# A change to a kernel

A Trainium2 kernel in raw Bass. Each change is traced through the code before it is run; then its result is given, and at the end why.

## The inputs

From the reference program:

~~~python
D_MODEL = 1024
BATCH = 1
SEQ = 512
DEPTH = 1
CHUNK = 64
Q_BLOCK = 128
EPS = 1e-6
GLA_HEADS = 4
GLA_DK = D_MODEL // 2 // GLA_HEADS
GLA_DV = D_MODEL // GLA_HEADS
GLA_GATE_RANK = 16
GLA_GATE_TEMP = 16.0
DSA_HEADS = 8
DSA_HEAD_DIM = 128
IDX_HEADS = 8
IDX_DIM = 64
TOPK_MAX = 256
N_GROUPS = 4
EXPERTS_PER_GROUP = 8
N_EXPERTS = N_GROUPS * EXPERTS_PER_GROUP
TOP_K_EXPERTS = 2
EXPERT_HIDDEN = D_MODEL // 2
GLA_QK_W = GLA_HEADS * GLA_DK
GLA_V_W = GLA_HEADS * GLA_DV
DSA_W = DSA_HEADS * DSA_HEAD_DIM
IN_SPLITS = (GLA_QK_W, GLA_QK_W, GLA_V_W, GLA_GATE_RANK, GLA_V_W,
             DSA_W, DSA_W, DSA_W, IDX_HEADS * IDX_DIM, IDX_DIM, IDX_HEADS,
             D_MODEL, D_MODEL)
IN_WIDTH = sum(IN_SPLITS)
kernel_name = "hybrid_gla_dsa_hiermoe_block"
_drawn_inputs = setup_inputs
def setup_inputs(seed: int = 0) -> dict:
    key = jax.random.key(seed)
    ks = jax.random.split(key, 24)
    f32 = jnp.float32
    L, D, F = DEPTH, D_MODEL, EXPERT_HIDDEN
    def nrm(k, shape, scale):
        return jax.random.normal(k, shape, f32) * scale
    return {
        "x": nrm(ks[0], (BATCH, SEQ, D), 1.0),
        "norm1_g": 1.0 + nrm(ks[1], (L, D), 0.05),
        "w_in": nrm(ks[2], (L, D, IN_WIDTH), D ** -0.5),
        "gla_w_a2": nrm(ks[3], (L, GLA_GATE_RANK, GLA_QK_W), GLA_GATE_RANK ** -0.5),
        "gla_b_a": nrm(ks[4], (L, GLA_QK_W), 0.02),
        "gla_norm_g": 1.0 + nrm(ks[5], (L, GLA_DV), 0.05),
        "dsa_q_norm_g": 1.0 + nrm(ks[6], (L, DSA_HEAD_DIM), 0.05),
        "dsa_k_norm_g": 1.0 + nrm(ks[7], (L, DSA_HEAD_DIM), 0.05),
        "idx_k_ln_g": 1.0 + nrm(ks[8], (L, IDX_DIM), 0.05),
        "idx_k_ln_b": nrm(ks[9], (L, IDX_DIM), 0.02),
        "w_branch_gla": nrm(ks[10], (L, GLA_V_W, D), GLA_V_W ** -0.5),
        "w_branch_dsa": nrm(ks[11], (L, DSA_W, D), DSA_W ** -0.5),
        "w_out": nrm(ks[12], (L, D, D), D ** -0.5),
        "norm2_g": 1.0 + nrm(ks[13], (L, D), 0.05),
        "w_router_group": nrm(ks[14], (L, D, N_GROUPS), D ** -0.5),
        "b_router_group": nrm(ks[15], (L, N_GROUPS), 0.01),
        "w_router_expert": nrm(ks[16], (L, D, N_EXPERTS), D ** -0.5),
        "b_router_expert": nrm(ks[17], (L, N_EXPERTS), 0.01),
        "w_exp_gate": nrm(ks[18], (L, N_EXPERTS, D, F), D ** -0.5),
        "w_exp_up": nrm(ks[19], (L, N_EXPERTS, D, F), D ** -0.5),
        "w_exp_down": nrm(ks[20], (L, N_EXPERTS, F, D), F ** -0.5),
    }
def setup_inputs(seed=0):
    import zlib
    import numpy as np
    out = dict(_drawn_inputs(seed))
    spreads = {}
    factors = {'gla_b_a': 5.175,
     'dsa_q_norm_g': 3.841,
     'dsa_k_norm_g': 3.947,
     'idx_k_ln_b': 3.817,
     'b_router_group': 31.508,
     'b_router_expert': 5.509}
    for name, (base, spread) in spreads.items():
        noise = np.random.default_rng([zlib.crc32(name.encode()), seed]).standard_normal(out[name].shape)
        drawn = base * np.exp(spread * noise) if base else spread * noise
        out[name] = __import__('jax').numpy.asarray(drawn.astype(out[name].dtype))
    for name, factor in factors.items():
        out[name] = (out[name] * factor).astype(out[name].dtype)
    return out
~~~

## The kernel

This version passes the check below. Parts that the changes do not touch are left out, as marked.

~~~python
from contextlib import ExitStack
import numpy as np
import concourse.bass as bass
from concourse import mybir
ALU = mybir.AluOpType
ACT = mybir.ActivationFunctionType
F32 = mybir.dt.float32
F32R = mybir.dt.float32r
BF16 = mybir.dt.bfloat16
I32 = mybir.dt.int32
U32 = mybir.dt.uint32
AX = mybir.AxisListType.X
P = 128
# ... lines 14 to 17 left out
TOP_E = 2
SLOTS = 64
NEG = -1.0e30
# ... lines 21 to 25 left out
    def did(self, instruction):
        instruction.then_inc(self.sem, 1)
        self.n += 1
        return self.n
    def settle(self, n=None):
        self.eng.wait_ge(self.sem, self.base + (self.n if n is None else n))
def encoder_block(nc, x, norm1_g, w_in, gla_w_a2, gla_b_a, gla_norm_g, dsa_q_norm_g, dsa_k_norm_g,
# ... lines 33 to 35 left out
    _, S, D = x.shape
    RANK = gla_w_a2.shape[1]
    DK = D // 2 // 4
    DV = gla_norm_g.shape[1]
    GH = D // DV
    HD = dsa_q_norm_g.shape[1]
    H = D // HD
    ID = idx_k_ln_g.shape[1]
    G = w_router_group.shape[2]
    NE = w_router_expert.shape[2]
# ... lines 46 to 49 left out
    T = S // P
    K = D // P
# ... lines 52 to 59 left out
    PAIRS = S * TOP_E
    MORE = (PAIRS - 1) // SLOTS
    ROWS = (NE + MORE) * SLOTS
    FIRST_MORE = NE * SLOTS
    MAX_TILES = S // SLOTS
# ... lines 65 to 72 left out
    row_token = nc.dram_tensor("row_token", (ROWS, 1), I32).ap()
# ... lines 74 to 76 left out
    with ExitStack() as ctx:
        def sem(name):
            return ctx.enter_context(nc.semaphore(name))
        def sb(name, shape, dt=F32):
            return ctx.enter_context(nc.sbuf_tensor(name, shape, dt))
# ... lines 82 to 86 left out
        bank = [ctx.enter_context(nc.psum_tensor(f"bank{i}", [P, 512], F32)) for i in range(8)]
        def piece(i, n=1, words=None, off=0):
            return arena[:, i * PIECE + off:i * PIECE + off + (words or n * PIECE - off)]
        def piece_r(i, words=PIECE, off=0):
# ... lines 91 to 99 left out
        dv = piece(6).rearrange("p (t d) -> p t d", t=T)
        gqT = piece(8, words=2048).rearrange("p (h t) -> p h t", h=GH)
        gk = piece(8, words=2048, off=2048).rearrange("p (t n) -> p t n", t=T)
        gates = [piece(i).rearrange("p (j t) -> p j t", j=K) for i in (5, 8)]
        wout_sb = [piece(i).rearrange("p (k n) -> p k n", k=K) for i in (4, 6)]
        mixT = piece(3).rearrange("p (k t) -> p k t", k=K)
        x_sb = piece(9).rearrange("p (t d) -> p t d", t=T)
        AT, BT = [piece(i).rearrange("p (k t) -> p k t", k=K) for i in (9, 10)]
        AT_lo, BT_lo = [piece_r(i).rearrange("p (k t) -> p k t", k=K) for i in (9, 10)]
        AT_hi, BT_hi = [piece_r(i).rearrange("p (k t) -> p k t", k=K) for i in (0, 7)]
# ... lines 110 to 115 stand in the diff
        SMALL = ID + 32 + IH
        wsm = m2(0, K * SMALL).rearrange("p (k n) -> p k n", k=K)
        wsm_lo = piece_r(11, K * SMALL).rearrange("p (k n) -> p k n", k=K)
        wsm_hi = piece_r(11, K * SMALL, K * SMALL).rearrange("p (k n) -> p k n", k=K)
        ki_raw, ki_cen, ki_sq = m2(832, 512), m2(1344, 512), m2(1856, 512)
        kiT = m2(2368, 512)
        relu = [m2(2880, 512), m2(832, 512)]
        wiT = m2(2880, 512)
        g_abs, g_min, g_log, g_kd = [piece(9, words=512, off=512 * i) for i in range(4)]
        wa2 = piece(9, words=GH * DK, off=2048)
        sq = [m2(0, 512), m2(512, 512)]
        rms = [m2(1024, 512), m2(1536, 512)]
        state = [piece(10, words=1024, off=1024 * i).rearrange("p (h v) -> p h v", h=GH) for i in range(2)]
        oscr = [m2(2816 + DV * i, DV) for i in range(GH)]
        gnorm = m2(3840, DV)
        prob = [m2(512 * i, 512) for i in range(3)]
        probT = [m2(1536 + 512 * i, 512) for i in range(3)]
        zrow = m2(3072, D)
        mtmp = [m2(512 * i, 512) for i in range(2)]
# ... lines 135 to 145 stand in the diff
            both = arena[:, a * PIECE:(b + 1) * PIECE]
            wgu.append((piece(a).rearrange("p (k f) -> p k f", k=K), piece(b).rearrange("p (k f) -> p k f", k=K),
                        both.rearrange("p (q w) -> p q w", w=PIECE)[:, ::(b - a), :].rearrange(
                            "p q (k f) -> p q k f", k=K)))
            wdn.append(piece(c).rearrange("p (k d) -> p k d", k=F // P))
        xg = [arena[:, 9 * PIECE + 1024 * i:9 * PIECE + 1024 * (i + 1)] for i in range(3)]
        hTe = [m2(512 * i, 512).rearrange("p (k s) -> p k s", k=K) for i in range(3)]
        silu_g, hid = m2(1536, 256), m2(1792, 256)
        hidT = m2(2048, 256).rearrange("p (c h s) -> p c h s", c=2, h=2)
        y_sb = [m2(2304 + 512 * i, 512) for i in range(3)]
        yg = [arena[:, 1024 * i:1024 * (i + 1)] for i in range(TOP_E * T)]
        ident = sb("ident", [P, P])
# ... lines 158 to 161 left out
        before = sb("before", [P, P], BF16)
        ones_b = sb("ones_b", [P, P], BF16)
# ... lines 164 to 167 left out
        bias = [bias0] + [sb(f"bias{i}", [P, (i + 1) * P]) for i in range(1, T)]
# ... lines 169 to 184 left out
        brt = sb("brt", [G + NE, 1])
        wr = sb("wr", [P, K, G + NE])
        tokid = sb("tokid", [P, T], I32)
        eio = sb("eio", [P, NE])
        gio = sb("gio", [P, NE])
        tio = sb("tio", [P, MORE])
        lg = sb("lg", [P, T, 8])
        tg = sb("tg", [P, T, G])
        v8 = sb("v8", [P, T, 8])
        i8 = sb("i8", [P, T, 8], U32)
        gid = sb("gid", [P, T])
        gw = sb("gw", [P, T])
        eid = sb("eid", [P, TOP_E, T])
        wt = sb("wt", [P, TOP_E, T])
        mask_b = sb("mask_b", [P, T, NE], BF16)
        rk = sb("rk", [P, TOP_E, T])
        rtmp = sb("rtmp", [P, TOP_E, T])
        isov = sb("isov", [P, TOP_E, T])
        rowf = sb("rowf", [P, TOP_E, T])
# ... lines 204 to 226 stand in the diff
        w_loaded = [sem(f"w_loaded{i}") for i in range(4)]
        wgu_loaded = [sem(f"wgu_loaded{i}") for i in range(3)]
        wdn_loaded = [sem(f"wdn_loaded{i}") for i in range(3)]
        xg_loaded = [sem(f"xg_loaded{i}") for i in range(3)]
        y_stored = [sem(f"y_stored{i}") for i in range(3)]
        yg_loaded = [sem(f"yg_loaded{i}") for i in range(TOP_E * T)]
        h2s_stored = [sem(f"h2s_stored{i}") for i in range(2)]
        B_IQ, B_GQ, B_GK, B_GV, B_GR, B_Q, B_DV, B_SA, B_END = 0, 1, 2, 3, 5, 7, 11, 13, 17
# ... lines 235 to 251 left out
        def _(sp):
            def load_quarter(q, src):
                sp.dma_start(quarter(w_raw, q), src).then_inc(w_loaded[q % 4], 16)
# ... lines 255 to 258 left out
            sp.wait_ge(s["wsm_zeroed"], 1)
            with nc.allow_non_contiguous_dma(reason="a few narrow columns, once"):
# ... lines 261 to 268 left out
                sp.dma_start(brt[0:G, :], b_router_group.rearrange("a p -> p a")).then_inc(small, 16)
# ... lines 270 to 330 left out
        def _(pe):
            mm, tr = nc.tensor.matmul, nc.tensor.transpose
# ... lines 333 to 504 left out
            def attend(u):
# ... lines 506 to 512 left out
                last.then_inc(s["av_done"], 1)
            pe.wait_ge(s["qk_ready"], 2 * H)
            pe.wait_ge(s["AT_ready"], 2 * T)
# ... lines 516 to 530 left out
            with pe.Fori(0, K, 2) as f:
                for j in range(2):
                    pe.wait_ge(s["f_free"], f + (j + 1))
                    for i, (src_hi, src_lo, which) in enumerate(((AT_hi, AT_lo, "AT"), (BT_hi, BT_lo, "BT"))):
                        q = Q_P + 2 * j + i
                        pe.wait_ge(s[which + "_hi_ready"], K)
                        pe.wait_ge(s["whi_ready"], f * 2 + (q + 1))
                        hi, lo = quarter(w_hi, q), quarter(w_lo, q)
                        for w, h in ((hi, src_hi), (hi, src_lo), (lo, src_hi)):
                            if h is src_lo:
                                pe.wait_ge(s[which + "_lo_ready"], K)
                            if w is lo:
                                pe.wait_ge(s["wlo_ready"], f * 2 + (q + 1))
                            for k in range(K):
                                last = mm(bank[2 * j + i][:, :], w[:, k, :], h[:, k, :],
                                          start=(w is hi and h is src_hi and k == 0), stop=(w is lo and k == K - 1))
                    last.then_inc(s["f_ready"], 1)
            def h2_transposes(t):
                pe.wait_ge(s["h2_ready"], t + 1)
                for hf in range(2):
                    if t >= 1:
                        pe.wait_ge(s["h2T_ready"], 2 * (t - 1) + hf + 1)
                    for k in range(4):
# ... lines 554 to 561 stand in the diff
                        pe.wait_ge(s["x2_ready"], 2 * (t - 2) + hf + 1)
                    for k in range(K):
                        last = mm(bank[4 + 2 * (t % 2) + hf][:, :], mixT[:, k, t * P:(t + 1) * P],
                                  wout_sb[hf][:, k, :], start=(k == 0), stop=(k == K - 1))
# ... lines 566 to 590 stand in the diff
                              ident[0:SLOTS, 0:SLOTS])
                last.then_inc(done, 1)
            def gate_up(sl, done):
                for k in range(K):
                    for hf in range(2):
                        last = mm(bank[0][hf * SLOTS:(hf + 1) * SLOTS, :], hTe[sl][:, k, :],
                                  wgu[sl][2][:, :, k, hf * HALF:(hf + 1) * HALF], start=(k == 0), stop=(k == K - 1))
                last.then_inc(done, 1)
            def hidden_transposes(done):
                for c in range(2):
                    last = tr(bank[5][:, c * P:(c + 1) * P], hid[:, c * P:(c + 1) * P], ident[:, :])
                last.then_inc(done, 1)
            def down(sl, done):
# ... lines 604 to 607 left out
                last.then_inc(done, 1)
            def run_expert(e, sl, up_round, has_next=True):
# ... lines 610 to 613 left out
                pe.wait_ge(s["he_ready"], e + 1)
# ... lines 615 to 617 left out
                pe.wait_ge(s["hid_ready"], e + 1)
                hidden_transposes(s["hidT_ps"])
                pe.wait_ge(s["hidT_ready"], e + 1)
# ... lines 621 to 645 left out
        def _(act):
            A = nc.scalar.activation
            act.wait_ge(s["eps_ready"], 1)
            for t in range(T):
                act.wait_ge(x_loaded[t], 16)
                A(xn[:, t, :], x_sb[:, t, :], ACT.Square, scale=float(D) ** -0.5,
                  accum_out=ms[:, t:t + 1]).then_inc(s["ms_ready"], 1)
# ... lines 653 to 657 left out
            done = [0]
# ... lines 659 to 733 left out
            for j in range(2 * H):
# ... lines 735 to 745 left out
                if r == 2:
                    act.wait_ge(s["o_ready"], 2 * t + 2)
                    for h in range(GH):
                        last = A(oscr[h], bank[3 + h // 2][:, (h % 2) * DV:(h % 2 + 1) * DV], ACT.Square,
                                 scale=float(DV) ** -0.5, accum_out=oms[:, t, h:h + 1])
# ... lines 751 to 762 left out
            def gate_tile(n):
                before_tile(N_SA + n)
                act.wait_ge(s["acc_ready"], N_SA + n + 1)
                A(gates[n // K][:, n % K, :], bank[n % 2][:, :], ACT.Exp, scale=-1.0)\
                    .then_inc(acc_free[n % 2], 1)
            def hi_of(dst, src, k, done_):
                A(dst[:, k, :], src[:, k, :], ACT.Copy).then_inc(s[done_], 1)
            first_free = max(u for u in range(UNITS) if gate_tiles(u)) + 1
            for u in range(UNITS + 2):
                if u < UNITS:
                    for n in gate_tiles(u):
                        gate_tile(n)
                    if u >= first_free:
                        act.wait_ge(s["acc_ready"], N_END)
# ... lines 777 to 780 left out
                    act.wait_ge(s["lmax_ready"], u + 1)
                    A(prob[u % 3][:, 0:n], prob[u % 3][:, 0:n], ACT.Exp, bias=nmx[:, u:u + 1],
                      scale=float(HD) ** -0.5, accum_out=psm[:, u:u + 1]).then_inc(s["prob_ready"], 1)
                if u >= 2:
                    v = u - 2
                    n = (v % T + 1) * P
                    act.wait_ge(s["pT_ready"], v + 1)
                    if v >= 3:
                        act.wait_ge(s["av_done"], v - 2)
                    A(probT[v % 3][:, 0:n], bank[4 + v % 2][:, 0:n], ACT.Copy).then_inc(s["pT_evicted"], 1)
                    if v % T == 0 and v >= T:
                        act.wait_ge(s["av_done"], v)
                        h = v // T - 1
                        A(BT[:, h, :], bank[6 + h % 2][:, :], ACT.Copy).then_inc(s["BT_ready"], 1)
                if u >= first_free and u - first_free < H - 2:
                    act.wait_ge(s["BT_ready"], u - first_free + 1)
                    hi_of(BT_hi, BT, u - first_free, "BT_hi_ready")
            act.wait_ge(s["av_done"], UNITS)
            A(BT[:, H - 1, :], bank[6 + (H - 1) % 2][:, :], ACT.Copy).then_inc(s["BT_ready"], 1)
            act.wait_ge(s["BT_ready"], H)
# ... lines 801 to 806 stand in the diff
                    act.wait_ge(h2s_stored[t % 2], 16 * (t // 2))
                    act.wait_ge(s["h2T_ps"], 2 * (t - 2) + 2)
                A(h2s[t % 2], x2[:, t, :], ACT.Square, scale=float(D) ** -0.5,
                  accum_out=ms[:, t:t + 1]).then_inc(s["h2_ms"], 1)
                act.wait_ge(s["h2_ms"], t + 1)
                A(ms[:, t:t + 1], ms[:, t:t + 1], ACT.Sqrt, bias=eps[:, 0:1]).then_inc(s["h2_rs"], 1)
                act.wait_ge(s["h2_ready"], t + 1)
                act.dma_start(h2_rows[t * P:(t + 1) * P, :], h2s[t % 2]).then_inc(h2s_stored[t % 2], 16)
                for hf in range(2):
# ... lines 816 to 824 stand in the diff
            A(wt[:, 1, :], wt[:, 1, :], ACT.Exp).then_inc(s["eexp_out"], 1)
            def store_y(row, sl, done):
                for hf in range(2):
                    act.dma_start(y_rows[bass.ds(row, SLOTS), hf * 512:(hf + 1) * 512],
                                  y_sb[sl][hf * SLOTS:(hf + 1) * SLOTS, :]).then_inc(done, 16)
            def run_expert(e, sl, rounds):
                act.wait_ge(s["gu_ready"], e + 1)
                A(silu_g, bank[0][:, 0:HALF], ACT.Silu).then_inc(s["silu_ready"], 1)
                act.wait_ge(s["hidT_ps"], e + 1)
                A(hidT, bank[5][:, 0:HALF].rearrange("p (c h s) -> p c h s", c=2, h=2), ACT.Copy)\
                    .then_inc(s["hidT_ready"], 1)
                act.wait_ge(s["y_ready"], e + 1)
                act.wait_ge(y_stored[sl], rounds * 32 + 32)
                A(y_sb[sl], bank[1][:, :], ACT.Copy).then_inc(s["act_s"], 1)
                act.wait_ge(s["act_s"], e + (T + 1))
# ... lines 840 to 846 left out
            with act.If(n_more > 0):
                with act.Fori(0, n_more) as t:
                    act.wait_ge(s["m_gu"], t + 1)
                    A(silu_g, bank[0][:, 0:HALF], ACT.Silu).then_inc(s["m_silu"], 1)
                    act.wait_ge(s["m_hT"], t + 1)
                    A(hidT, bank[5][:, 0:HALF].rearrange("p (c h s) -> p c h s", c=2, h=2), ACT.Copy)\
                        .then_inc(s["m_hTs"], 1)
                    act.wait_ge(s["m_y"], t + 2)
                    act.wait_ge(y_stored[2], 32 * (E3 // 3 + 1))
                    act.wait_ge(s["m_st"], t * 32 + 32)
                    A(y_sb[2], bank[1][:, :], ACT.Copy).then_inc(s["act_s"], 1)
                    act.wait_ge(s["act_s"], t + (NE + T + 1))
                    store_y(t * SLOTS + FIRST_MORE, 2, s["m_st"])
            for t in range(T):
                act.wait_ge(s["out_ready"], t + 1)
                act.dma_start(outd[:, t, :], x2[:, t, :]).then_inc(s["out_stored"], 16)
            act.wait_ge(s["out_stored"], 16 * T)
        @block.vector
        def _(dve):
            V = nc.vector
            st = Steps(dve, s["dve_s"])
# ... lines 868 to 874 left out
                V.tensor_scalar(xn[:, t, :], x_sb[:, t, :], rs[:, t:t + 1], None, ALU.mult).then_inc(s["xn_ready"], 1)
            dve.wait_ge(s["small_loaded"], 16 * SMALL_DMAS)
            dve.wait_ge(s["wsm_hi_ready"], 1)
            V.tensor_tensor(wsm_lo, wsm, wsm_hi.bitcast(F32), ALU.subtract).then_inc(s["wsm_lo_ready"], 1)
# ... lines 879 to 884 left out
            V.tensor_copy(ki_raw[0:ID, :], bank[6][0:ID, :]).then_inc(s["ki_evicted"], 1)
# ... lines 886 to 899 left out
            V.tensor_scalar(kiT[0:ID, :], kiT[0:ID, :], lngb[:, 1:2], None, ALU.add).then_inc(s["kiT_ready"], 1)
# ... lines 901 to 944 left out
                V.tensor_tensor(g_log, g_min, g_abs, ALU.subtract).then_inc(s["la_ready"], 1)
                topk_round()
                dve.wait_ge(s["kd_ready"], t + 1)
                V.tensor_tensor(gk[:, t, :], gk[:, t, :], g_kd, ALU.mult).then_inc(s["kdec_ready"], 1)
# ... lines 949 to 962 left out
                V.tensor_tensor(qk[:, j, :], qk[:, j, :], rms[j % 2], ALU.mult).then_inc(s["qk_ready"], 1)
# ... lines 964 to 1009 left out
            for u in range(UNITS + 1):
                if u < UNITS:
                    i = u % T
                    n = (i + 1) * P
                    dve.wait_ge(s["logit_ready"], u + 1)
                    if u >= 3:
                        dve.wait_ge(s["pT_ready"], u - 2)
# ... lines 1017 to 1020 left out
                    V.tensor_scalar(nmx[:, u:u + 1], mxl[:, u:u + 1], -float(HD) ** -0.5, None, ALU.mult)\
                        .then_inc(s["lmax_ready"], 1)
                if u >= 1:
                    v = u - 1
                    n = (v % T + 1) * P
                    dve.wait_ge(s["prob_ready"], v + 1)
                    st.did(V.reciprocal(prc[:, v:v + 1], psm[:, v:v + 1]))
                    st.settle()
                    V.tensor_scalar(prob[v % 3][:, 0:n], prob[v % 3][:, 0:n], prc[:, v:v + 1], None, ALU.mult)\
                        .then_inc(s["probn_ready"], 1)
# ... lines 1031 to 1035 left out
            for i in range(2):
                dve.wait_ge(acc_free[i], N_END // 2)
                dve.wait_ge(s["av_done"], UNITS)
                V.engine_nop().then_inc(s["f_free"], 1)
            sigmoid(0)
            for f in range(K):
                b0 = 2 * (f % 2)
                dve.wait_ge(s["f_ready"], f + 1)
                st.settle()
                st.did(V.tensor_tensor(mixT[:, f, :], bank[b0][:, :], gates[0][:, f, :], ALU.mult))
                V.tensor_tensor(mtmp[f % 2], bank[b0 + 1][:, :], gates[1][:, f, :], ALU.mult)\
                    .then_inc(s["f_free"], 1)
                st.settle()
                dve.wait_ge(s["f_free"], f + 3)
                V.tensor_tensor(mixT[:, f, :], mixT[:, f, :], mtmp[f % 2], ALU.add).then_inc(s["mix_ready"], 1)
                if f + 1 < K:
# ... lines 1052 to 1058 stand in the diff
                                    x2[:, t, hf * BLK:(hf + 1) * BLK], ALU.add).then_inc(s["x2_ready"], 1)
                dve.wait_ge(s["h2_rs"], t + 1)
                st.did(V.reciprocal(rs[:, t:t + 1], ms[:, t:t + 1]))
                st.settle()
# ... lines 1063 to 1108 stand in the diff
            st.did(V.tensor_scalar(wt[:, 0, :], wt[:, 1, :], 1.0, None, ALU.add))
            st.settle()
            st.did(V.tensor_tensor(gw[:, :], gw[:, :], wt[:, 0, :], ALU.mult))
            st.settle()
# ... lines 1113 to 1169 stand in the diff
                dve.wait_ge(s["silu_ready"], e + 1)
                V.tensor_tensor(hid, silu_g, bank[0][:, HALF:F], ALU.mult).then_inc(s["hid_ready"], 1)
                if has_next:
                    dve.wait_ge(s["xg_T"], e + 2)
                    evict_gathered((sl + 1) % 3, s["he_ready"])
            dve.wait_ge(s["xg_T"], 1)
            evict_gathered(0, s["he_ready"])
            with dve.Fori(0, E3 // 3) as r:
# ... lines 1178 to 1181 left out
            dve.wait_ge(s["own_ready"], 1)
            n_more = dve.value_load(own_i[0:1, MORE:MORE + 1], min_val=0, max_val=MORE)
            with dve.If(n_more > 0):
                with dve.Fori(0, n_more) as t:
                    dve.wait_ge(s["m_T"], t + 1)
# ... lines 1187 to 1189 left out
                    last.then_inc(s["m_he"], 1)
                    dve.wait_ge(s["m_silu"], t + 1)
                    V.tensor_tensor(hid, silu_g, bank[0][:, HALF:F], ALU.mult).then_inc(s["m_hid"], 1)
            for t in range(T):
                for k in range(TOP_E):
                    dve.wait_ge(yg_loaded[TOP_E * t + k], 16)
# ... lines 1196 to 1200 left out
                last.then_inc(s["out_ready"], 1)
        @block.gpsimd
        def _(pool):
            Q = nc.gpsimd
            st = Steps(pool, s["pool_s"])
# ... lines 1206 to 1208 left out
            Q.memset(eps[:, :], EPS).then_inc(s["eps_ready"], 1)
            step(Q.memset(gaT[:, :], 1.0))
            Q.memset(wsm[:, :, :], 0.0).then_inc(s["wsm_zeroed"], 1)
# ... lines 1212 to 1230 left out
            Q.memset(bias0[0:CHUNK, CHUNK:P], NEG).then_inc(s["bias_ready"], 1)
# ... lines 1232 to 1238 left out
            pool.engine_nop().then_inc(s["consts_done"], 1)
            def split_lo(first, end):
                for q in range(first, end):
                    pool.wait_ge(s["whi_ready"], q + 1)
                    Q.tensor_tensor(quarter(w_lo, q), quarter(w_raw, q), quarter(w_hi, q).bitcast(F32),
                                    ALU.subtract).then_inc(s["wlo_ready"], 1)
            tab = row_token.rearrange("(p n) a -> p (n a)", p=SLOTS)
            pool.dma_start(tab, no_token[0:SLOTS, :]).then_inc(s["table_zero"], 16)
            with nc.allow_non_contiguous_dma(reason="the routers' columns"):
                pool.dma_start(wr[:, :, G:G + NE], w_router_expert[0].rearrange("(k p) n -> p k n", p=P))\
                    .then_inc(s["wr_loaded"], 16)
            pool.wait_ge(s["xn_ready"], T)
            pool.dma_start(wa2[0:RANK, :], gla_w_a2[0]).then_inc(s["gla_loaded"], 16)
            pool.dma_start(wa2[RANK:RANK + 1, :], gla_b_a).then_inc(s["gla_loaded"], 16)
            pool.dma_start(gnorm[:, :], gla_norm_g[0].partition_broadcast(P)).then_inc(s["gla_loaded"], 16)
            split_lo(0, N_SA)
            pool.wait_ge(s["o_normed"], T)
            step(Q.memset(zrow, 0.0))
            zp = (ROWS - FIRST_MORE) // 8
            pool.dma_start(y_rows[FIRST_MORE:ROWS].rearrange("(p r) d -> p r d", r=8),
                           zrow[0:zp].unsqueeze(1).to_broadcast([zp, 8, D])).then_inc(s["rows_zeroed"], 16)
            split_lo(N_SA, Q_P + 4)
            for src, lo, hi, which in ((AT, AT_lo, AT_hi, "AT"), (BT, BT_lo, BT_hi, "BT")):
                for k in range(K):
                    pool.wait_ge(s[which + "_hi_ready"], k + 1)
                    Q.tensor_tensor(lo[:, k, :], src[:, k, :], hi[:, k, :].bitcast(F32), ALU.subtract)\
                        .then_inc(s[which + "_lo_ready"], 1)
            split_lo(Q_P + 4, Q_END)
            pool.wait_ge(s["mix_ready"], K)
# ... lines 1268 to 1280 stand in the diff
            pool.wait_ge(s["idx_loaded"], 16)
            for i in range(2):
                pool.wait_ge(h2s_stored[i], 16 * (T // 2))
            def gather(sl, tokens, done):
                pool.indirect_dma_start(
# ... lines 1286 to 1292 stand in the diff
                gather(e % 3, idx_all[:, e:e + 1], xg_loaded[e % 3])
            pool.wait_ge(s["own_ready"], 1)
# ... lines 1295 to 1300 stand in the diff
                        pool.wait_ge(s["m_T"], t)
                    pool.dma_start(idx_more[:, :], row_token[FIRST_MORE + t * SLOTS:FIRST_MORE + (t + 1) * SLOTS, :])\
                        .then_inc(s["m_idx"], 16)
                    pool.wait_ge(s["m_idx"], 16 * (t + 1))
                    gather(0, idx_more[:, :], s["m_xg"])
            with pool.If(n_more > 0):
# ... lines 1307 to 1312 stand in the diff
                        out=yg[TOP_E * t + k], out_offset=None, in_=y_rows,
                        in_offset=bass.IndirectOffsetOnAxis(ap=row_i[:, k, t:t + 1], axis=0),
                        bounds_check=ROWS - 1, oob_is_err=False).then_inc(yg_loaded[TOP_E * t + k], 16)
_NAMES = ['x', 'norm1_g', 'w_in', 'gla_w_a2', 'gla_b_a', 'gla_norm_g', 'dsa_q_norm_g', 'dsa_k_norm_g',
          'idx_k_ln_g', 'idx_k_ln_b', 'w_branch_gla', 'w_branch_dsa', 'w_out', 'norm2_g',
          'w_router_group', 'b_router_group', 'w_router_expert', 'b_router_expert',
          'w_exp_gate', 'w_exp_up', 'w_exp_down']
# ... lines 1320 to 1328 left out
    shape = arrays["x_in"].shape
# ... lines 1330 to 1333 left out
~~~

## The check

Each version is built for the chip and then run in the instruction-level simulator with its race detector on. The run must end, and the outputs must be finite and agree with the reference within bounds. A version can fail by a data race, a semaphore race, a deadlock, NaN or inf, wrong values, a read of memory that it has not written, or a refusal by the build. The simulator fills memory that was never written with NaN and refuses most reads of bytes that still belong to an earlier tile.

## Change 1, to the kernel above

~~~diff
--- before.py
+++ after.py
@@ -110,6 +110,7 @@
         h2T = piece(9).rearrange("p (k t) -> p k t", k=K)
         xn = piece(10).rearrange("p (t d) -> p t d", t=T)
         qiT = piece(10).rearrange("p (h t) -> p h t", h=IH)
+        C_RANK, C_COUNT = T * (G + NE), T * (G + NE) + T * NE
         x2 = piece(10).rearrange("p (t d) -> p t d", t=T)
         def m2(off, words):
             return work[:, off:off + words]
@@ -135,11 +136,12 @@
         h2s = [m2(1024 * i, 1024) for i in range(2)]
         g2b = m2(2048, 1024)
         lgT = m2(3072, 512)
-        le = m2(0, T * NE).rearrange("p (t e) -> p t e", t=T)
-        pen = m2(128, T * NE).rearrange("p (t e) -> p t e", t=T)
-        oh = m2(256, TOP_E * T * NE).rearrange("p (k t e) -> p k t e", k=TOP_E, t=T)
-        cnt, more, xinc, mbase = [m2(1024 + NE * i, NE) for i in range(4)]
-        own = m2(512, MORE * NE).rearrange("p (m e) -> p m e", m=MORE)
+        le = m2(3584, T * NE).rearrange("p (t e) -> p t e", t=T)
+        oh = m2(3584 + T * NE, TOP_E * T * NE).rearrange("p (k t e) -> p k t e", k=TOP_E, t=T)
+        pen = m2(3584 + 3 * T * NE, TOP_E * NE).rearrange("p (k e) -> p k e", k=TOP_E)
+        own = piece(9, words=MORE * NE, off=3072).rearrange("p (m e) -> p m e", m=MORE)
+        base_of = piece(9, words=T * NE, off=3072 + MORE * NE).rearrange("p (t e) -> p t e", t=T)
+        cnt, more, xinc, mbase = [piece(9, words=NE, off=3072 + (MORE + T + i) * NE) for i in range(4)]
         slot_pieces = [(0, 5, 8), (1, 7, 6), (2, 3, 4)]
         wgu, wdn = [], []
         for a, b, c in slot_pieces:
@@ -204,23 +206,23 @@
         tabf = sb("tabf", [P, TOP_E, T])
         row_i = sb("row_i", [P, TOP_E, T], I32)
         tab_i = sb("tab_i", [P, TOP_E, T], I32)
+        tab_more = sb("tab_more", [P, TOP_E, T], I32)
         ownf = sb("ownf", [P, MORE + 1])
         own_i = sb("own_i", [P, MORE + 1], I32)
         idx_all = sb("idx_all", [SLOTS, NE], I32)
         idx_more = sb("idx_more", [SLOTS, 1], I32)
-        names = """consts_done eps_ready small_loaded wsm_zeroed ms_ready xn_ready xT_ready hT_hi_ready hT_lo_ready wsm_hi_ready wsm_lo_ready whi_ready wlo_ready AT_hi_ready AT_lo_ready BT_hi_ready BT_lo_ready wout_loaded
-            acc_ready small_ready ki_evicted small_evicted ki_mean_ready ki_cen_ready ki_sq_ready ki_var_ready
-            kiT_ready wi_ps wi_ready qiT_ready idx_logit_ready relu_ready relu_used
-            qk_sq_ready qk_ms_ready qk_rms_ready qk_ready bias_ready
-            gv_ready a_ready a_abs a_exp la_ready suf_ready kd_ready kdec_ready ind_ready decay_ready kv_ready
-            state_ready o_ready oms_ready o_normed oT_ready AT_ready
-            logit_ready lmax_ready prob_ready probn_ready pT_ready pT_evicted av_done BT_ready
-            gates_ready f_free f_ready mix_ready x_again x_out_ready x2_ready h2_ms h2_ready h2_stored h2T_ps h2T_ready
-            lgT_ps lgT_ready lg_ps gexp_in gexp_out eexp_in eexp_out maskb_ready rank_ready tab_ready
-            table_zero scattered idx_loaded own_ready
-            wring_free xg_T he_ready gu_ready silu_ready hid_ready hidT_ps hidT_ready y_ready
-            m_w m_idx m_xg m_T m_he m_gu m_silu m_hid m_hT m_hTs m_y m_st
-            wr_loaded rows_zeroed oln_ready rs_ready ki_std_ready ors_ready h2_rs gla_loaded g2_loaded out_ready out_stored dve_s act_s pool_s""".split()
+        names = """consts_done eps_ready small_loaded wsm_zeroed ms_ready xn_ready xT_ready hT_hi_ready hT_lo_ready
+            wsm_hi_ready wsm_lo_ready whi_ready wlo_ready AT_hi_ready AT_lo_ready BT_hi_ready BT_lo_ready
+            wout_loaded acc_ready small_ready ki_evicted small_evicted ki_mean_ready ki_cen_ready ki_sq_ready
+            ki_var_ready kiT_ready wi_ps wi_ready idx_logit_ready relu_ready relu_used qk_sq_ready qk_ms_ready
+            qk_rms_ready qk_ready bias_ready a_ready a_abs a_exp la_ready suf_ready kd_ready kdec_ready
+            ind_ready decay_ready kv_ready state_ready o_ready oms_ready o_normed oT_ready AT_ready logit_ready
+            lmax_ready prob_ready probn_ready pT_ready pT_evicted av_done BT_ready f_free f_ready mix_ready
+            x_again x_out_ready x2_ready h2_ms h2_ready h2T_ps h2T_ready lgT_ps lgT_ready lg_ps gexp_in gexp_out
+            eexp_in eexp_out maskb_ready rank_ready counts_ready tab_ready rows_ready scattered_more table_zero
+            scattered idx_loaded own_ready xg_T he_ready gu_ready silu_ready hid_ready hidT_ps hidT_ready
+            y_ready m_w m_idx m_xg m_T m_he m_gu m_silu m_hid m_hT m_hTs m_y m_st wr_loaded rows_zeroed rs_ready
+            ki_std_ready ors_ready h2_rs gla_loaded g2_loaded out_ready out_stored dve_s act_s pool_s""".split()
         s = {n: sem(n) for n in names}
         acc_free = [sem(f"acc_free{i}") for i in range(2)]
         x_loaded = [sem(f"x_loaded{i}") for i in range(T)]
@@ -554,8 +556,24 @@
                         last = tr(bank[hf][:, k * P:(k + 1) * P], h2s[t % 2][:, (4 * hf + k) * P:(4 * hf + k + 1) * P],
                                   ident[:, :])
                     last.then_inc(s["h2T_ps"], 1)
+            def router_logits(t):
+                pe.wait_ge(s["h2T_ready"], 2 * t + 2)
+                for k in range(K):
+                    last = mm(bank[2][0:G + NE, t * P:(t + 1) * P], wr[:, k, :], h2T[:, k, t * P:(t + 1) * P],
+                              start=(k == 0), stop=(k == K - 1))
+                last.then_inc(s["lgT_ps"], 1)
+                pe.wait_ge(s["lgT_ready"], t + 1)
+                tr(bank[3][:, t * (G + NE):(t + 1) * (G + NE)], lgT[0:G + NE, t * P:(t + 1) * P],
+                   ident[0:G + NE, 0:G + NE]).then_inc(s["lg_ps"], 1)
+            def ranks(t):
+                pe.wait_ge(s["maskb_ready"], t + 1)
+                for j in range(t + 1):
+                    last = mm(bank[3][:, C_RANK + t * NE:C_RANK + (t + 1) * NE], (before if j == t else ones_b)[:, :],
+                              mask_b[:, j, :], start=(j == 0), stop=(j == t))
+                last.then_inc(s["rank_ready"], 1)
             pe.wait_ge(s["mix_ready"], K)
             pe.wait_ge(s["wout_loaded"], 32)
+            pe.wait_ge(s["wr_loaded"], 16)
             for t in range(T):
                 for hf in range(2):
                     if t >= 2:
@@ -566,25 +584,17 @@
                     last.then_inc(s["x_out_ready"], 1)
                 if t >= 1:
                     h2_transposes(t - 1)
+                    if t >= 2:
+                        ranks(t - 2)
+                    router_logits(t - 1)
             h2_transposes(T - 1)
-            pe.wait_ge(s["h2T_ready"], 2 * T)
-            pe.wait_ge(s["wr_loaded"], 16)
-            for k in range(K):
-                last = mm(bank[2][0:G + NE, :], wr[:, k, :], h2T[:, k, :], start=(k == 0), stop=(k == K - 1))
-            last.then_inc(s["lgT_ps"], 1)
-            pe.wait_ge(s["lgT_ready"], 1)
-            for t in range(T):
-                last = tr(bank[3][:, t * (G + NE):(t + 1) * (G + NE)], lgT[0:G + NE, t * P:(t + 1) * P],
-                          ident[0:G + NE, 0:G + NE])
-            last.then_inc(s["lg_ps"], 1)
-            pe.wait_ge(s["maskb_ready"], 1)
-            for t in range(T):
-                for j in range(t + 1):
-                    mm(bank[4][:, t * NE:(t + 1) * NE], (before if j == t else ones_b)[:, :], mask_b[:, j, :],
-                       start=(j == 0), stop=(j == t))
+            ranks(T - 2)
+            router_logits(T - 1)
+            ranks(T - 1)
             for j in range(T):
-                last = mm(bank[5][:, 0:NE], ones_b[:, :], mask_b[:, j, :], start=(j == 0), stop=(j == T - 1))
-            last.then_inc(s["rank_ready"], 1)
+                last = mm(bank[3][:, C_COUNT:C_COUNT + NE], ones_b[:, :], mask_b[:, j, :],
+                          start=(j == 0), stop=(j == T - 1))
+            last.then_inc(s["counts_ready"], 1)
             def gather_transposes(b, done):
                 for k in range(K):
                     last = tr(bank[4][:, k * SLOTS:(k + 1) * SLOTS], xg[b][0:SLOTS, k * P:(k + 1) * P],
@@ -801,6 +811,7 @@
             for h in range(H - 2, H):
                 hi_of(BT_hi, BT, h, "BT_hi_ready")
             split_hi(Q_END - 1)
+            act.wait_ge(s["rows_zeroed"], 16)
             for t in range(T):
                 act.wait_ge(s["x2_ready"], 2 * t + 2)
                 if t >= 2:
@@ -816,9 +827,9 @@
                     act.wait_ge(s["h2T_ps"], 2 * t + hf + 1)
                     A(h2T[:, 4 * hf:4 * hf + 4, t * P:(t + 1) * P],
                       bank[hf][:, :].rearrange("p (k t) -> p k t", k=4), ACT.Copy).then_inc(s["h2T_ready"], 1)
-            act.wait_ge(s["lgT_ps"], 1)
-            act.wait_ge(s["rows_zeroed"], 16)
-            A(lgT[0:G + NE, :], bank[2][0:G + NE, :], ACT.Identity, bias=brt[:, 0:1]).then_inc(s["lgT_ready"], 1)
+                act.wait_ge(s["lgT_ps"], t + 1)
+                A(lgT[0:G + NE, t * P:(t + 1) * P], bank[2][0:G + NE, t * P:(t + 1) * P], ACT.Identity,
+                  bias=brt[:, 0:1]).then_inc(s["lgT_ready"], 1)
             act.wait_ge(s["gexp_in"], 1)
             A(tg[:, :, :], tg[:, :, :], ACT.Exp).then_inc(s["gexp_out"], 1)
             act.wait_ge(s["eexp_in"], 1)
@@ -1052,7 +1063,8 @@
                     sigmoid(f + 1)
             dve.wait_ge(s["x_again"], 16)
             dve.wait_ge(s["g2_loaded"], 16)
-            for t in range(T):
+            dve.wait_ge(s["rows_zeroed"], 16)
+            def add_and_norm(t):
                 for hf in range(2):
                     dve.wait_ge(s["x_out_ready"], 2 * t + hf + 1)
                     V.tensor_tensor(x2[:, t, hf * BLK:(hf + 1) * BLK], bank[4 + 2 * (t % 2) + hf][:, :],
@@ -1063,46 +1075,100 @@
                 dve.wait_ge(s["x2_ready"], 2 * t + 2)
                 V.scalar_tensor_tensor(h2s[t % 2], x2[:, t, :], rs[:, t:t + 1], g2b, ALU.mult, ALU.mult)\
                     .then_inc(s["h2_ready"], 1)
-            dve.wait_ge(s["lg_ps"], 1)
-            for i in range(2):
-                dve.wait_ge(h2s_stored[i], 16 * (T // 2))
-            lps = bank[3][:, 0:T * (G + NE)].rearrange("p (t n) -> p t n", t=T)
+            def choose(t):
+                logits_ = bank[3][:, t * (G + NE):(t + 1) * (G + NE)]
+                dve.wait_ge(s["lg_ps"], t + 1)
+                st.did(V.tensor_copy(lg[:, t, 0:G], logits_[:, 0:G]))
+                st.did(V.tensor_copy(le[:, t, :], logits_[:, G:G + NE]))
+                st.settle()
+                st.did(V.max(v8[:, t, :], lg[:, t, :]))
+                st.settle()
+                st.did(V.max_index(i8[:, t, :], v8[:, t, :], lg[:, t, :]))
+                st.did(V.tensor_scalar(tg[:, t, :], lg[:, t, 0:G], v8[:, t, 0:1], None, ALU.subtract))
+                st.settle()
+                st.did(V.tensor_copy(gid[:, t:t + 1], i8[:, t, 0:1]))
+                st.settle()
+                st.did(V.tensor_scalar(pen[:, 0, :], gio[:, :], gid[:, t:t + 1], NEG, ALU.not_equal, ALU.mult))
+                st.settle()
+                st.did(V.tensor_tensor(le[:, t, :], le[:, t, :], pen[:, 0, :], ALU.add))
+                st.settle()
+                st.did(V.max(v8[:, t, :], le[:, t, :]))
+                st.settle()
+                st.did(V.max_index(i8[:, t, :], v8[:, t, :], le[:, t, :]))
+                st.settle()
+                st.did(V.tensor_copy(eid[:, :, t], i8[:, t, 0:TOP_E]))
+                st.settle()
+                for k in range(TOP_E):
+                    st.did(V.tensor_scalar(oh[:, k, t, :], eio[:, :], eid[:, k, t:t + 1], None, ALU.is_equal))
+                st.settle()
+                V.tensor_tensor(mask_b[:, t, :], oh[:, 0, t, :], oh[:, 1, t, :], ALU.add)\
+                    .then_inc(s["maskb_ready"], 1)
+                st.did(V.tensor_tensor(wt[:, 1, t:t + 1], v8[:, t, 1:2], v8[:, t, 0:1], ALU.subtract))
+            def place(t):
+                dve.wait_ge(s["rank_ready"], t + 1)
+                for k in range(TOP_E):
+                    st.did(V.tensor_tensor_reduce(out=pen[:, k, :], in0=bank[3][:, C_RANK + t * NE:C_RANK + (t + 1) * NE],
+                                                  in1=oh[:, k, t, :], scale=1.0, scalar=0.0, op0=ALU.mult, op1=ALU.add,
+                                                  accum_out=rk[:, k, t:t + 1]))
+                st.settle()
+                st.did(V.scalar_tensor_tensor(tabf[:, :, t], rk[:, :, t], float(NE), eid[:, :, t], ALU.mult, ALU.add))
+                st.settle()
+                V.tensor_copy(tab_i[:, :, t], tabf[:, :, t]).then_inc(s["tab_ready"], 1)
             st.did(V.memset(lg[:, :, :], NEG))
-            st.settle()
-            st.did(V.tensor_copy(lg[:, :, 0:G], lps[:, :, 0:G]))
-            st.did(V.tensor_copy(le[:, :, :], lps[:, :, G:G + NE]))
-            st.settle()
             for t in range(T):
-                st.did(V.max(v8[:, t, :], lg[:, t, :]))
-            st.settle()
-            for t in range(T):
-                st.did(V.max_index(i8[:, t, :], v8[:, t, :], lg[:, t, :]))
-            V.tensor_tensor(tg[:, :, :], lg[:, :, 0:G], v8[:, :, 0:1].to_broadcast([P, T, G]), ALU.subtract)\
-                .then_inc(s["gexp_in"], 1)
-            st.settle()
-            st.did(V.tensor_copy(gid[:, :], i8[:, :, 0]))
-            st.settle()
-            for t in range(T):
-                st.did(V.tensor_scalar(pen[:, t, :], gio[:, :], gid[:, t:t + 1], NEG, ALU.not_equal, ALU.mult))
-            st.settle()
-            st.did(V.tensor_tensor(le[:, :, :], le[:, :, :], pen[:, :, :], ALU.add))
-            st.settle()
-            dve.wait_ge(s["gexp_in"], 1)
-            for t in range(T):
-                st.did(V.max(v8[:, t, :], le[:, t, :]))
-            st.settle()
-            for t in range(T):
-                st.did(V.max_index(i8[:, t, :], v8[:, t, :], le[:, t, :]))
-            V.tensor_tensor(wt[:, 1, :], v8[:, :, 1], v8[:, :, 0], ALU.subtract).then_inc(s["eexp_in"], 1)
-            st.settle()
+                add_and_norm(t)
+                if t >= 2:
+                    place(t - 2)
+                if t >= 1:
+                    choose(t - 1)
+            place(T - 2)
+            choose(T - 1)
+            place(T - 1)
+            st.settle()
+            V.engine_nop().then_inc(s["gexp_in"], 1)
+            V.engine_nop().then_inc(s["eexp_in"], 1)
+            dve.wait_ge(s["counts_ready"], 1)
+            st.did(V.tensor_copy(cnt, bank[3][:, C_COUNT:C_COUNT + NE]))
+            st.settle()
+            st.did(V.tensor_scalar(more, cnt, float(SLOTS), None, ALU.is_gt))
+            for m in range(2, MAX_TILES):
+                st.settle()
+                st.did(V.scalar_tensor_tensor(more, cnt, float(SLOTS * m), more, ALU.is_gt, ALU.add))
+            st.did(V.memset(mbase, 1.0))
+            st.settle()
+            st.did(V.tensor_tensor_scan(xinc, mbase, more, 0.0, ALU.mult, ALU.add))
+            st.settle()
+            st.did(V.tensor_tensor(more, xinc, more, ALU.subtract))
+            st.did(V.tensor_tensor(own[:, :, :], xinc.unsqueeze(1).to_broadcast([P, MORE, NE]),
+                                   tio[:, :].unsqueeze(2).to_broadcast([P, MORE, NE]), ALU.is_le))
+            st.did(V.tensor_copy(ownf[:, MORE:MORE + 1], xinc[:, NE - 1:NE]))
+            st.settle()
+            st.did(V.tensor_scalar(mbase, more, float(SLOTS), float(FIRST_MORE - SLOTS), ALU.mult, ALU.add))
+            st.did(V.reduce_sum(ownf[:, 0:MORE], own[:, :, :], AX))
+            st.settle()
+            st.did(V.tensor_scalar(ownf[:, 0:MORE], ownf[:, 0:MORE], float(NE - 1), None, ALU.min))
+            st.settle()
+            V.tensor_copy(own_i[:, :], ownf[:, :]).then_inc(s["own_ready"], 1)
             for k in range(TOP_E):
-                st.did(V.tensor_copy(eid[:, k, :], i8[:, :, k]))
-            st.settle()
-            for k in range(TOP_E):
-                for t in range(T):
-                    st.did(V.tensor_scalar(oh[:, k, t, :], eio[:, :], eid[:, k, t:t + 1], None, ALU.is_equal))
-            st.settle()
-            V.tensor_tensor(mask_b[:, :, :], oh[:, 0], oh[:, 1], ALU.add).then_inc(s["maskb_ready"], 1)
+                st.did(V.tensor_tensor(base_of[:, :, :], oh[:, k], mbase.unsqueeze(1).to_broadcast([P, T, NE]),
+                                       ALU.mult))
+                st.settle()
+                st.did(V.reduce_sum(rtmp[:, k, :], base_of[:, :, :], AX))
+                st.settle()
+            st.did(V.tensor_scalar(isov[:, :, :], rk[:, :, :], float(SLOTS), None, ALU.is_ge))
+            st.did(V.scalar_tensor_tensor(rowf[:, :, :], eid[:, :, :], float(SLOTS), rk[:, :, :], ALU.mult, ALU.add))
+            st.did(V.tensor_tensor(rtmp[:, :, :], rtmp[:, :, :], rk[:, :, :], ALU.add))
+            st.settle()
+            st.did(V.tensor_tensor(oh[:, :, :, 0], rtmp[:, :, :], rowf[:, :, :], ALU.subtract))
+            st.did(V.scalar_tensor_tensor(tabf[:, :, :], rtmp[:, :, :], -float(ROWS), isov[:, :, :], ALU.add, ALU.mult))
+            st.settle()
+            st.did(V.tensor_tensor(oh[:, :, :, 0], oh[:, :, :, 0], isov[:, :, :], ALU.mult))
+            st.did(V.tensor_scalar(tabf[:, :, :], tabf[:, :, :], float(ROWS), None, ALU.add))
+            st.settle()
+            st.did(V.tensor_tensor(rowf[:, :, :], rowf[:, :, :], oh[:, :, :, 0], ALU.add))
+            st.did(V.tensor_copy(tab_more[:, :, :], tabf[:, :, :]))
+            st.settle()
+            V.tensor_copy(row_i[:, :, :], rowf[:, :, :]).then_inc(s["rows_ready"], 1)
             dve.wait_ge(s["gexp_out"], 1)
             st.did(V.reduce_sum(gw[:, :], tg[:, :, :], AX))
             dve.wait_ge(s["eexp_out"], 1)
@@ -1113,57 +1179,7 @@
             st.did(V.reciprocal(wt[:, 0, :], gw[:, :]))
             st.settle()
             st.did(V.tensor_tensor(wt[:, 1, :], wt[:, 1, :], wt[:, 0, :], ALU.mult))
-            dve.wait_ge(s["rank_ready"], 1)
-            st.did(V.tensor_copy(cnt[:, :], bank[5][:, 0:NE]))
-            st.settle()
-            st.did(V.tensor_scalar(more[:, :], cnt[:, :], float(SLOTS), None, ALU.is_gt))
-            for m in range(2, MAX_TILES):
-                st.settle()
-                st.did(V.scalar_tensor_tensor(more[:, :], cnt[:, :], float(SLOTS * m), more[:, :], ALU.is_gt, ALU.add))
-            st.did(V.memset(mbase[:, :], 1.0))
-            st.settle()
-            st.did(V.tensor_tensor_scan(xinc[:, :], mbase[:, :], more[:, :], 0.0, ALU.mult, ALU.add))
-            st.settle()
-            st.did(V.tensor_tensor(more[:, :], xinc[:, :], more[:, :], ALU.subtract))
-            st.settle()
-            st.did(V.tensor_scalar(mbase[:, :], more[:, :], float(SLOTS), float(FIRST_MORE - SLOTS), ALU.mult, ALU.add))
-            rank = bank[4][:, 0:T * NE].rearrange("p (t e) -> p t e", t=T)
-            for k in range(TOP_E):
-                st.did(V.tensor_tensor(pen[:, :, :], oh[:, k], rank, ALU.mult))
-                st.settle()
-                st.did(V.reduce_sum(rk[:, k, :], pen[:, :, :], AX))
-                st.settle()
-                st.did(V.tensor_tensor(pen[:, :, :], oh[:, k], mbase[:, :].unsqueeze(1).to_broadcast([P, T, NE]),
-                                       ALU.mult))
-                st.settle()
-                st.did(V.reduce_sum(rtmp[:, k, :], pen[:, :, :], AX))
-                st.settle()
-            st.did(V.tensor_scalar(isov[:, :, :], rk[:, :, :], float(SLOTS), None, ALU.is_ge))
-            st.did(V.scalar_tensor_tensor(rowf[:, :, :], eid[:, :, :], float(SLOTS), rk[:, :, :], ALU.mult, ALU.add))
-            st.did(V.scalar_tensor_tensor(tabf[:, :, :], rk[:, :, :], float(NE), eid[:, :, :], ALU.mult, ALU.add))
-            st.did(V.tensor_tensor(rtmp[:, :, :], rtmp[:, :, :], rk[:, :, :], ALU.add))
-            st.settle()
-            for dst, src in ((row_i, rowf), (tab_i, tabf)):
-                st.did(V.tensor_tensor(oh[:, :, :, 0], rtmp[:, :, :], src[:, :, :], ALU.subtract))
-                st.settle()
-                st.did(V.tensor_tensor(oh[:, :, :, 0], oh[:, :, :, 0], isov[:, :, :], ALU.mult))
-                st.settle()
-                st.did(V.tensor_tensor(src[:, :, :], src[:, :, :], oh[:, :, :, 0], ALU.add))
-                st.settle()
-                last = V.tensor_copy(dst[:, :, :], src[:, :, :])
-                if dst is tab_i:
-                    last.then_inc(s["tab_ready"], 1)
-                else:
-                    st.did(last)
-            st.did(V.tensor_tensor(own[:, :, :], xinc[:, :].unsqueeze(1).to_broadcast([P, MORE, NE]),
-                                   tio[:, :].unsqueeze(2).to_broadcast([P, MORE, NE]), ALU.is_le))
-            st.settle()
-            st.did(V.reduce_sum(ownf[:, 0:MORE], own[:, :, :], AX))
-            st.did(V.tensor_copy(ownf[:, MORE:MORE + 1], xinc[:, NE - 1:NE]))
-            st.settle()
-            st.did(V.tensor_scalar(ownf[:, 0:MORE], ownf[:, 0:MORE], float(NE - 1), None, ALU.min))
-            st.settle()
-            V.tensor_copy(own_i[:, :], ownf[:, :]).then_inc(s["own_ready"], 1)
+            st.settle()
             def evict_gathered(sl, done):
                 V.tensor_copy(hTe[sl], bank[4][:, :].rearrange("p (k s) -> p k s", k=K)).then_inc(done, 1)
             def run_expert(e, sl, has_next=True):
@@ -1268,13 +1284,15 @@
             pool.wait_ge(s["rows_zeroed"], 16)
             pool.dma_start(g2b, norm2_g[0].partition_broadcast(P)).then_inc(s["g2_loaded"], 16)
             pool.wait_ge(s["table_zero"], 16)
-            pool.wait_ge(s["tab_ready"], 1)
-            for k in range(TOP_E):
-                for t in range(T):
-                    pool.indirect_dma_start(
-                        out=row_token, out_offset=bass.IndirectOffsetOnAxis(ap=tab_i[:, k, t:t + 1], axis=0),
-                        in_=tokid[:, t:t + 1], in_offset=None, bounds_check=ROWS - 1, oob_is_err=False)\
-                        .then_inc(s["scattered"], 16)
+            def scatter(entries, k, t, end, done):
+                pool.indirect_dma_start(
+                    out=row_token, out_offset=bass.IndirectOffsetOnAxis(ap=entries[:, k, t:t + 1], axis=0),
+                    in_=tokid[:, t:t + 1], in_offset=None, bounds_check=end - 1, oob_is_err=False)\
+                    .then_inc(done, 16)
+            for t in range(T):
+                pool.wait_ge(s["tab_ready"], t + 1)
+                for k in range(TOP_E):
+                    scatter(tab_i, k, t, FIRST_MORE, s["scattered"])
             pool.wait_ge(s["scattered"], 16 * TOP_E * T)
             pool.dma_start(idx_all[:, :], row_token[0:FIRST_MORE].rearrange("(r e) a -> r (e a)", e=NE))\
                 .then_inc(s["idx_loaded"], 16)
@@ -1286,7 +1304,7 @@
                     out=xg[sl][0:SLOTS, :], out_offset=None, in_=h2_rows,
                     in_offset=bass.IndirectOffsetOnAxis(ap=tokens, axis=0),
                     bounds_check=S - 1, oob_is_err=False).then_inc(done, 16)
-            pool.wait_ge(s["lgT_ready"], 1)
+            pool.wait_ge(s["lgT_ready"], T)
             for e in range(NE):
                 if e >= 3:
                     pool.wait_ge(s["xg_T"], e - 2)
@@ -1295,6 +1313,11 @@
             n_more = pool.value_load(own_i[0:1, MORE:MORE + 1], min_val=0, max_val=MORE)
             with pool.If(n_more > 0):
                 pool.wait_ge(s["xg_T"], NE)
+                pool.wait_ge(s["rows_ready"], 1)
+                for t in range(T):
+                    for k in range(TOP_E):
+                        scatter(tab_more, k, t, ROWS, s["scattered_more"])
+                pool.wait_ge(s["scattered_more"], 16 * TOP_E * T)
             for t in range(MORE):
                 with pool.If(n_more > t):
                     if t >= 1:
@@ -1307,6 +1330,7 @@
                 pool.wait_ge(s["m_st"], n_more * 32 + 32)
             for sl in range(3):
                 pool.wait_ge(y_stored[sl], 32 * (1 + E3 // 3 + (1 if sl < NE % 3 else 0)))
+            pool.wait_ge(s["rows_ready"], 1)
             for t in range(T):
                 for k in range(TOP_E):
                     pool.indirect_dma_start(
~~~

### Trace

1. Hunks in order.
 - C_RANK and C_COUNT. T=4, G+NE=36, NE=32, so C_RANK=144 and C_COUNT=272.
 - le, oh and pen move to work words 3584 and up. own, base_of, cnt, more, xinc and mbase move to piece 9 from word 3072.
 - tab_more is new; the names list gains counts_ready, rows_ready and scattered_more and loses several names.
 - PE: router_logits(t) on bank 2 and bank 3, ranks(t) and the counts in bank 3, interleaved with the output tiles.
 - ACT: rows_zeroed is waited for earlier; lgT is copied per tile.
 - DVE: add_and_norm, choose and place per tile, then the overflow arithmetic.
 - Pool: scatters per tile, a second scatter through tab_more, a gather wait of lgT_ready T, and a rows_ready wait.

2. Work words. le is 3584..3712, oh 3712..3968, pen 3968..4032. lgT is 3072..3584 and g2b 2048..3072, so they are disjoint. zrow is 3072..4096 and is the source of a DMA. DVE has `dve.wait_ge(s["rows_zeroed"], 16)` before the tile loop, and ACT waits for it before its own. y_sb[2] is 3328..3840 and overlaps le and oh. It is written after y_ready, which follows hid_ready, which DVE issues after the final `st.settle()`. This closes.

3. Piece 9. h2T fills all 4096 words. own is 3072..3552, base_of 3552..3680, and the four count rows 3680..3808, over h2T's k=6 and 7. Their first write follows counts_ready, incremented on PE after router_logits(3). Matmuls complete in order, so h2T's readers have finished. xg covers 0..3072 only. The gathers wait for `lgT_ready` T, which follows lgT_ps 4, after the last h2T read. Closed.

4. Does dropping DVE's h2s_stored waits expose hTe (0..1536) over h2s? Pool waits for both stores before any gather; then come xg_loaded, xg_T and evict_gathered. Closed by `pool.wait_ge(h2s_stored[i], 16 * (T // 2))`.

5. Deadlock, first trip. PE does out(0), out(1), h2_transposes(0), then router_logits(0), which needs h2T_ready 2 and lgT_ready 1. ACT at t=0 gives both and needs lgT_ps 1. DVE add(1) needs h2_rs 2, then choose(0) needs lg_ps 1.
 Middle: PE out(2), h2_transposes(1), ranks(0) on maskb_ready 1 from choose(0), router_logits(1). ACT at t=1 needs lgT_ps 2, available after ranks(0). DVE add(2), place(0) on rank_ready 1, choose(1).
 Last: h2_transposes(3), ranks(2) on maskb_ready 3, router_logits(3), ranks(3) on maskb_ready 4, counts. DVE runs place(2), choose(3), place(3). No cycle appears.

6. PSUM bits. Each router group starts with start=True on bank 2, quadrants 0 and 1. That clears bits, not data, and earlier tiles' groups are finished. In bank 3 the transposes, rank groups and count group are opened one after another on PE; no two are open at once. Columns are 0..144, 144..272 and 272..304. Values stay intact.

7. Bank 2 between PE and ACT. router_logits(t) writes bank 2 after router_logits(t-1) has waited for lgT_ready t, so ACT's read is done. Closed.

8. Bank 3 between PE and DVE. choose(t) reads logits after lg_ps t+1. PE's next write there is ranks(t), behind `pe.wait_ge(s["maskb_ready"], t + 1)`, which follows choose's settled reads. That side closes.
 Does anything hold PE back while place(t) reads the ranks? place reads `in0=bank[3][:, C_RANK + t * NE:...]` after rank_ready t+1. After ranks(0), PE runs router_logits(1), whose waits are h2T_ready 4 and lgT_ready 2. Both come from ACT's tile 1 and neither depends on place(0). So `tr(bank[3][:, ...])` of tile 1 is unordered with place(0)'s read. The same holds for place(1) with tile 2 and place(2) with tile 3.

9. The tightest case is the last. ranks(3) increments rank_ready to 4, and PE at once issues
 `last = mm(bank[3][:, C_COUNT:C_COUNT + NE], ones_b[:, :], mask_b[:, j, :], ...)`
 four times with no wait between. DVE is released by the same increment into two tensor_tensor_reduce instructions that read bank 3 over all 128 partitions. The columns are disjoint (240..272 against 272..304), but the bank and the quadrants are the same. The Trainium skill's PSUM page states that two engines on one bank and quadrant at once raise PSUM_COLLISION, disjoint columns included, and that guarding must be by bank rather than by address. The removed code put ranks in bank 4 and counts in bank 5, with one increment after both, so DVE read only after PE had stopped. The new code has no such wait.

10. Same-engine reuse on DVE. place(3) ends with `V.tensor_copy(tab_i[:, :, t], tabf[:, :, t]).then_inc(s["tab_ready"], 1)`, uncounted by st. tabf is overwritten later by the tab_more arithmetic, and DVE never waits for tab_ready. Later counted DVE instructions are settled in between, and the queue is strict FIFO, so the read precedes the write in practice. The removed code waited for gexp_in before overwriting v8 in a similar position. This is a weaker doubt. mask_b's read of oh is covered through counts_ready.

11. Values. The first scatter uses rk*32+eid; a rank of 64 or more gives at least 2048 and is dropped by bounds FIRST_MORE. tab_more is (r-3008)*isov+3008, which is r for overflow and 3008, out of bounds, otherwise. mbase is more*64+1984, plus rank 64, giving 2048 for the first extra tile. row_i selects the same formula. The logits, gid, tg and v8 uses in choose are settled between steps. lg's padding is NEG before the loop, closed by the settles in add_and_norm.

12. DMA. The per-tile tab_i columns are complete at tab_ready t+1. idx_all is loaded after scattered reaches 128. The second scatter runs after idx_loaded, and scattered_more reaches 128 before idx_more loads. row_i is guarded by rows_ready before the final gathers. Closed.

13. Operands. tensor_tensor_reduce takes one PSUM tensor and one SBUF tensor, writes fp32 and accumulates into fp32 rk. That is one PSUM input, as required. Whether removed names occur in left-out lines cannot be seen.

14. Weighing. Space, counts, values and progress all close. The open item is bank 3: PE writes transposes and counts while DVE's place reads the same bank and quadrants, with nothing ordering them, nearest in time at place(3) against the count matmuls. If the race detector works by bank, this is met first. If it compares bytes only, the disjoint columns escape it. The forecast is a PSUM bank conflict, with real doubt.

Verdict before the run: it fails with a data race (chance of passing: 45 in 100).

### Result

The version failed with a data race.

~~~text
PsumBankConflict: PSUM bank conflict (core 0): DVE READ(bank3) and the earlier PE WRITE(bank3) both use PSUM bank 3, partitions 0-31, and nothing orders them: the earlier instruction is PE instruction #3185 and engine DVE is only synchronized with PE instructions through #3184.
Prior Instruction I-3797 :  PE Matmult wait:S[lgT_ready]>=2 out=[dt.float32@bank3_set+36:[[512, 128], [1, 36]]] in=[dt.float32@ident_set:[[128, 36], [1, 36]], dt.float32@work_set+3200:[[4096, 36], [1, 128]]] start_tensor_calc=True stop_tensor_calc=True is_transpose=True tile_size=(64, 128) tile_position=(0, 0)  update:S[lg_ps]++1
Current Instruction I-6138 : DVE TENSOR_TENSOR_REDUCE wait:S[rank_ready]>=1 out=[dt.float32@work_set+3968:[[4096, 128], [1, 32]], dt.float32@rk_set:[[8, 128], [1, 1]]] in=[dt.float32@bank3_set+144:[[512, 128], [1, 32]], dt.float32@work_set+3712:[[4096, 128], [1, 32]], 0, 1] isa_opcode=174 verify=True op_name=TENSOR_TENSOR_REDUCE rd1_en=True subdim=0 shape=CustomDveShape.TTSS imm2=0.0 row=2 perf_max=0 stateful=False 
~~~

## Trying a fix

Step 8 found it: I-3797 is tile 1's transpose into bank 3 at word 36, I-6138 place(0)'s read at word 144. PE must wait for place(t-1)'s tab_ready before that transpose. Step 9's count matmuls in bank 3 need tab_ready T.

~~~diff
--- before.py
+++ after.py
@@ -564,4 +564,6 @@
                 last.then_inc(s["lgT_ps"], 1)
                 pe.wait_ge(s["lgT_ready"], t + 1)
+                if t >= 1:
+                    pe.wait_ge(s["tab_ready"], t)
                 tr(bank[3][:, t * (G + NE):(t + 1) * (G + NE)], lgT[0:G + NE, t * P:(t + 1) * P],
                    ident[0:G + NE, 0:G + NE]).then_inc(s["lg_ps"], 1)
@@ -592,4 +594,5 @@
             router_logits(T - 1)
             ranks(T - 1)
+            pe.wait_ge(s["tab_ready"], T)
             for j in range(T):
                 last = mm(bank[3][:, C_COUNT:C_COUNT + NE], ones_b[:, :], mask_b[:, j, :],
~~~

place settles both bank 3 reads before tab_ready, so every later PE write follows them. The new risk is deadlock. place(0) needs add_and_norm(2), whose ACT tile follows lgT_ps 2, raised before the blocked transpose; tile 2 repeats this. place(2) and place(3) need only ranks already issued. No cycle appears. A fault in the moved buffers or the second scatter may still be hidden, but their printed orders close. Chance of passing: 83 in 100.

The patched version passed the check.

The run confirms that `tab_ready` orders PE behind `place` on bank 3 and that the added waits do not deadlock; the patched version was not run on a chip. This is a cure, and the packing into bank 3 and the tile-by-tile order stay. Among what is given up are the overlap of `place(t)` with the next tile's logit transpose, and of `place(3)` with the count matmuls. The two waits were not tested separately.

## Why change 1 failed

The deciding rule is in the Trainium skill's PSUM page, and the message applies it: two engines must not use one bank and quadrant at once, even at disjoint columns. By that page an overlap on a chip raises PSUM_COLLISION, and reads can return wrong data. Before the change, ranks and counts had banks of their own, and a single `rank_ready` increment came after both.

The trace in hindsight. Step 8 decided it. Step 9's count matmuls against `place(3)` are a further unordered pair, which the message does not show; the patched version orders them by a wait for `tab_ready` T.

Step 11 is false in "row_i selects the same formula": `row_i` holds eid*64+rk for ranks below 64 and r otherwise, with no 3008 sentinel.

The result settles step 14's doubt: for two engines in PSUM the check works by bank and quadrant, not by bytes. Step 10 rests on later counted DVE instructions being settled before `tabf` is overwritten, with no DVE wait for that copy's own increment; the patched version keeps those lines and passed, which settles only the simulator. Step 13 left removed names in unprinted lines open, and the failing version did reach simulation.

To carry over. When PE work is interleaved per tile and its results are packed into one PSUM bank, check for each VectorE or ScalarE access to that bank which wait puts it after PE's earlier writes to the same bank and quadrant, and which wait holds PE's next write there until it is done, whatever the columns.
